# A change to a kernel

A Trainium2 kernel in raw Bass. Each change is traced through the code before it is run; then its result is given, and at the end why.

## The inputs

From the reference program:

~~~python
D_MODEL = 1024
BATCH = 1
SEQ = 256
DEPTH = 2
N_META = 16
N_EVEN = (DEPTH + 1) // 2
N_ODD = DEPTH // 2
EPS = 1e-6
CONV_CH = D_MODEL // 2
CONV_WIDTH = 31
SB_HEADS = 8
SB_HEAD_DIM = 64
SB_WIDTH = SB_HEADS * SB_HEAD_DIM
Q_BLOCK = 128
EVEN_IN = 2 * CONV_CH + 3 * SB_WIDTH
EVEN_MIX = CONV_CH + SB_WIDTH
LRU_WIDTH = 1408
LRU_BLOCKS = 16
LRU_BLOCK_DIM = LRU_WIDTH // LRU_BLOCKS
LRU_CONV_WIDTH = 4
LRU_C = 8.0
D_FF = 2688
N_EXPERTS = 8
TOP_K = 2
D_FF_EXPERT = 3584
kernel_name = 'hybrid_conv_stickbreak_rglru_moe'
_drawn_inputs = setup_inputs
def setup_inputs(seed: int = 0) -> dict:
    key = jax.random.key(seed)
    ks = list(jax.random.split(key, 40))
    D = D_MODEL
    PE, PO = N_EVEN, N_ODD
    def nrm(k, shape, scale):
        return scale * jax.random.normal(k, shape, jnp.float32)
    def gain(k, shape):
        return 1.0 + 0.05 * jax.random.normal(k, shape, jnp.float32)
    u = jax.random.uniform(ks[26], (PO, LRU_WIDTH), jnp.float32, 0.9, 0.999)
    p = u ** (1.0 / LRU_C)
    lru_lambda = jnp.log(p) - jnp.log1p(-p)
    return {
        'x': nrm(ks[0], (BATCH, SEQ, D), 1.0),
        'meta_tokens': nrm(ks[1], (N_META, D), 1.0),
        'mix_norm_even': gain(ks[2], (PE, D)),
        'w_in_even': nrm(ks[3], (PE, D, EVEN_IN), D ** -0.5),
        'conv_w': nrm(ks[4], (PE, CONV_WIDTH, CONV_CH), CONV_WIDTH ** -0.5),
        'conv_b': nrm(ks[5], (PE, CONV_CH), 0.01),
        'conv_ln_g': gain(ks[6], (PE, CONV_CH)),
        'conv_ln_b': nrm(ks[7], (PE, CONV_CH), 0.01),
        'q_norm_g': gain(ks[8], (PE, SB_HEAD_DIM)),
        'k_norm_g': gain(ks[9], (PE, SB_HEAD_DIM)),
        'w_out_even': nrm(ks[10], (PE, EVEN_MIX, D), EVEN_MIX ** -0.5),
        'ffn_norm_even': gain(ks[11], (PE, D)),
        'ffn_w_gate': nrm(ks[12], (PE, D, D_FF), D ** -0.5),
        'ffn_w_up': nrm(ks[13], (PE, D, D_FF), D ** -0.5),
        'ffn_w_down': nrm(ks[14], (PE, D_FF, D), D_FF ** -0.5),
        'mix_norm_odd': gain(ks[15], (PO, D)),
        'w_in_odd': nrm(ks[16], (PO, D, 2 * LRU_WIDTH), D ** -0.5),
        'lru_conv_w': nrm(ks[17], (PO, LRU_CONV_WIDTH, LRU_WIDTH), LRU_CONV_WIDTH ** -0.5),
        'lru_conv_b': nrm(ks[18], (PO, LRU_WIDTH), 0.01),
        'gate_r_w': nrm(ks[19], (PO, LRU_BLOCKS, LRU_BLOCK_DIM, LRU_BLOCK_DIM), LRU_BLOCK_DIM ** -0.5),
        'gate_r_b': nrm(ks[20], (PO, LRU_WIDTH), 0.01),
        'gate_i_w': nrm(ks[21], (PO, LRU_BLOCKS, LRU_BLOCK_DIM, LRU_BLOCK_DIM), LRU_BLOCK_DIM ** -0.5),
        'gate_i_b': nrm(ks[22], (PO, LRU_WIDTH), 0.01),
        'lru_lambda': lru_lambda,
        'w_out_odd': nrm(ks[23], (PO, LRU_WIDTH, D), LRU_WIDTH ** -0.5),
        'ffn_norm_odd': gain(ks[24], (PO, D)),
        'router_w': nrm(ks[25], (PO, D, N_EXPERTS), D ** -0.5),
        'moe_w_gate': nrm(ks[27], (PO, N_EXPERTS, D, D_FF_EXPERT), D ** -0.5),
        'moe_w_up': nrm(ks[28], (PO, N_EXPERTS, D, D_FF_EXPERT), D ** -0.5),
        'moe_w_down': nrm(ks[29], (PO, N_EXPERTS, D_FF_EXPERT, D), D_FF_EXPERT ** -0.5),
    }
def setup_inputs(seed=0):
    import zlib
    import numpy as np
    out = dict(_drawn_inputs(seed))
    spreads = {}
    factors = {'conv_ln_b': 3.759, 'q_norm_g': 2.806, 'gate_r_b': 31.391, 'gate_i_b': 8.0}
    for name, (base, spread) in spreads.items():
        noise = np.random.default_rng([zlib.crc32(name.encode()), seed]).standard_normal(out[name].shape)
        drawn = base * np.exp(spread * noise) if base else spread * noise
        out[name] = __import__('jax').numpy.asarray(drawn.astype(out[name].dtype))
    for name, factor in factors.items():
        out[name] = (out[name] * factor).astype(out[name].dtype)
    return out
~~~

## The kernel

This version passes the check below. Parts that the changes do not touch are left out, as marked.

~~~python
import numpy as np
import concourse.bass as bass
from concourse import mybir
from contextlib import ExitStack
F32 = mybir.dt.float32
F32R = mybir.dt.float32r
I32 = mybir.dt.int32
ALU = mybir.AluOpType
ACT = mybir.ActivationFunctionType
AX = mybir.AxisListType
D = 1024
SEQ = 256
META = 16
T = SEQ + META
KD = D // 128
EPS = 1e-6
CONV_CH = 512
CONV_W = 31
HEADS = 8
HD = 64
CT = CONV_CH // 128
# ... lines 22 to 35 left out
VEC = {}
# ... lines 37 to 42 left out
NVEC = _at
QSTART = (0, 128, 256)
# ... lines 45 to 55 left out
NCON = _at
RANK_OF_ITEM = (0, 4, 1, 5, 2, 6, 3, 7)
LARGE = 4
def shape_constants():
    c = np.zeros((128, NCON), np.float32)
    p = np.arange(128)[:, None]
    m = np.arange(128)[None, :]
    def put(name, a):
        c[:, CON[name][0]:CON[name][0] + CON[name][1]] = a
    put("ident", p == m)
    put("headblk", p // HD == m // HD)
    put("tri_ge", p >= m)
    put("tri_lt", p < m)
    put("iota", m)
    mask = np.zeros((128, NS), np.float32)
    for ch in range(3):
        key = KSTART[ch] + p
        query = np.arange(QSTART[ch], T)[None, :]
        mask[:, QOFF[ch]:QOFF[ch] + QCOUNT[ch]] = (key < query) & (key >= 128 * ch)
    put("mask", mask)
    put("negmask", -mask)
    e = np.arange(NE)
    put("tie", (e[None, :] < e[:, None]).reshape(1, -1))
    put("erow", e[None, :])
    put("first", 1000.0 * (e[None, :] == 0))
    put("turn_of", np.repeat(np.array(RANK_OF_ITEM[1:]), NE)[None, :])
    return c
# ... lines 83 to 85 left out
BAND_TILES = [(m, g, i) for ms in BAND_UNITS for m in ms for g in range(2) for i in band_inputs(m)]
def unit_table():
    units = []
    for c in range(2):
        units.append(("w_in_even", 256 * c, KD, 256))
        units.append(("w_in_even", CONV_CH + 256 * c, KD, 256))
    for c in range(4):
# ... lines 93 to 98 stand in the diff
        w = min(256, D_FF - 256 * c)
        units.append(("ffn_w_gate", 256 * c, KD, w))
        units.append(("ffn_w_up", 256 * c, KD, w))
    for c in range(4):
        for k0 in range(0, KF, 8):
            units.append(("ffn_w_down", (256 * c, k0), min(8, KF - k0), 256))
    for c in range((KL + 1) // 2):
        for base in (LRU, 0):
            units.append(("w_in_odd", base + 256 * c, KD, min(256, LRU - 256 * c)))
    at = 0
    for ms in BAND_UNITS:
        n = sum(2 * len(band_inputs(m)) for m in ms)
        units.append(("band", at, n, 128))
        at += n
    for k0 in range(0, KL, 2):
# ... lines 114 to 130 stand in the diff
WIDTH = 2048
PER_ITEM = 3 * sum(WIDTHS) * D // (128 * WIDTH)
assert PER_ITEM % MOE_RAW == 0 and PER_ITEM % HI == 0
# ... lines 134 to 139 left out
assert [m for ms in RECUR_AT.values() for m in ms] == list(range(KL))
# ... lines 141 to 154 left out
def trunk_kernel(nc, a, out):
    base = [(nc.sbuf_base + 63) // 64 * 64]
    ctx = ExitStack()
    def sb(name, shape, dt=F32):
        n = 4
        for s in shape[1:]:
            n *= s
        t = nc.alloc_sbuf_tensor_at(name, shape, dt, offset=base[0])
        base[0] += (n + 31) // 32 * 32
        return t
    with ctx:
# ... lines 166 to 168 left out
        whi = [sb(f"whi{i}", [128, WIDTH], F32R) for i in range(HI)]
        con = sb("con", [128, NCON])
        vec = sb("vec", [128, NVEC])
# ... lines 172 to 181 left out
        mix_hi = sb("mix_hi", [128, KD, T], F32R)
        mix_lo = sb("mix_lo", [128, KD, T], F32R)
        qf = sb("qf", [128, CT, T])
        kf = sb("kf", [128, CT, T])
        vf = sb("vf", [128, 3, 512])
# ... lines 187 to 193 stand in the diff
        ww = sb("ww", [128, 2, 2, NS])
        e_end = base[0]
# ... lines 196 to 226 left out
        gain = sb("gain", [128, D])
# ... lines 228 to 277 left out
        P = ctx.enter_context(nc.psum_tensor("P", [128, 8, 512], F32))
# ... lines 279 to 281 left out
        def v(name, i=0, n=1):
            o = VEC[name][0] + i
            return vec[:, o:o + n]
        def sem(name):
            return ctx.enter_context(nc.semaphore(name))
# ... lines 287 to 295 left out
        lo_ready = sem("lo_ready")
        unit_used = sem("unit_used")
        sq_ready, ss_ready, root_ready, nf_ready, nhi_ready, norm_ready = (
            sem(n) for n in ("sq_ready", "ss_ready", "root_ready", "nf_ready", "nhi_ready", "norm_ready"))
        dve_step = sem("dve_step")
        act_step = sem("act_step")
# ... lines 302 to 309 stand in the diff
        qk_ss, qk_root, qk_normed = (sem(n) for n in ("qk_ss", "qk_root", "qk_normed"))
        z_done, zm_ready, ln_ready, l_ready, r_done, wz_ready, wexp_ready, w_ready, pv_done = (
            sem(n) for n in ("z_done", "zm_ready", "ln_ready", "l_ready", "r_done", "wz_ready", "wexp_ready",
                             "w_ready", "pv_done"))
        attn_hi, attn_lo = sem("attn_hi"), sem("attn_lo")
# ... lines 315 to 339 left out
        view = {"w_in_even": km(a["w_in_even"][0]), "w_v": km(a["w_in_even"][0])[:, :, 2 * CONV_CH + 1024:EVEN_IN],
                "w_out_even": km(a["w_out_even"][0]), "ffn_w_gate": km(a["ffn_w_gate"][0]),
                "ffn_w_up": km(a["ffn_w_up"][0]), "ffn_w_down": km(a["ffn_w_down"][0]),
# ... lines 343 to 350 stand in the diff
                return view[name][:, at[1]:at[1] + k, at[0]:at[0] + w]
            return view[name][:, 0:k, at:at + w]
        def unit_width(u):
            return UNITS[u][2] * UNITS[u][3]
# ... lines 355 to 360 left out
        def lo(u):
            return raw_lo[u % RAW][:, :]
# ... lines 363 to 378 left out
        def _(sp):
# ... lines 380 to 382 left out
            sp.dma_start(vec[:, :], a["vec"]).then_inc(params_in, 16)
            for u in range(U_MOE):
                if u == 2:
                    sp.dma_start(con[:, :], a["con"]).then_inc(con_in, 16)
                if u >= RAW:
                    sp.wait_ge(unit_used, u - RAW + 1)
# ... lines 389 to 391 left out
            sp.wait_ge(unit_used, U_BAND)
            sp.dma_start(gain[:, :], a["gain"].to_broadcast([128, D])).then_inc(gain_in, 16)
# ... lines 394 to 397 left out
            def load_expert(i, e, first=False):
                def load(k, src, kk):
                    if first and k < 6:
                        sp.wait_ge(y_ready, KL)
                    elif first and k < MOE_RAW - 1:
                        sp.wait_ge(unit_used, U_MOE + (k - 6) - RAW + 1)
                    elif first and k == MOE_RAW - 1:
                        sp.wait_ge(unit_used, U_MOE)
                    else:
                        sp.wait_ge(unit_used, nth(i, PER_ITEM, U_MOE + k - MOE_RAW + 1))
# ... lines 408 to 436 left out
        @block.gpsimd
        def _(pool):
# ... lines 439 to 458 stand in the diff
                m0, n = ms[0], len(ms)
                pool.wait_ge(xb_lo_ready, len(BAND_UNITS))
                if j >= 1:
                    pool.wait_ge(xi_ready, j)
                pool.tensor_tensor(xbf[:, 0:n], xb_hi[:, m0:m0 + n].bitcast(F32), xb_lo[:, m0:m0 + n].bitcast(F32),
                                   ALU.add).then_inc(xi_sum, 1)
# ... lines 465 to 468 left out
        def _(act):
# ... lines 470 to 474 left out
            def split_hi(u):
                act.wait_ge(raw_full[u % RAW], 16 * (u // RAW + 1))
                if u >= HI:
                    act.wait_ge(unit_used, u - HI + 1)
                w = unit_width(u)
                act.activation(whi[u % HI][:, 0:w], raw[u % RAW][:, 0:w], ACT.Copy).then_inc(hi_ready, 1)
            def inverse_root(dst, total, n, ready):
                step(act.activation(dst, total, ACT.Ln, scale=1.0 / n, bias=eps[:, 0:1]))
                act.activation(dst, dst, ACT.Exp, scale=-0.5).then_inc(ready, 1)
# ... lines 484 to 487 left out
            def norm_high(n):
                act.wait_ge(ss_ready, n + 1)
                inverse_root(rs[:, 0], P[:, 7, 0:T], D, root_ready)
# ... lines 491 to 510 stand in the diff
                    if u == 3:
                        act.wait_ge(uin_ready, 1)
# ... lines 513 to 519 stand in the diff
                        act.activation(dst[:, c:c + 2], P[:, pair(u):pair(u) + 2, 0:T], ACT.Copy).then_inc(qk_copied, 1)
                        c = 2 * (u - U_Q)
                        act.activation(scr[:, c:c + 2, :], P[:, pair(u):pair(u) + 2, 0:T], ACT.Square)\
                            .then_inc(qk_squared, 1)
                    if u == U_V + 1:
                        act.wait_ge(unit_used, u + 1)
                        act.activation(vf[:, 0:2], P[:, 4:6, :], ACT.Copy)
                        act.activation(vf[:, 2], P[:, 0, :], ACT.Copy).then_inc(v_copied, 1)
                    if u >= U_K:
                        n = u - U_K
                        act.wait_ge(qk_ss, n + 1)
                        if n >= 1:
                            act.wait_ge(qk_normed, 2 * n)
# ... lines 533 to 540 stand in the diff
                    if u == U_OUT_E:
                        act.preload_act_table_set("natural_log_exp_and_others")
                    square_pair(1, u - U_OUT_E)
                    if u == U_FFN1 - 1:
                        norm_high(1)
                elif U_FFN1 <= u < U_FFN2 and (u - U_FFN1) % 2 == 1:
                    j = (u - U_FFN1) // 2
                    n = min(2, KF - 2 * j)
                    act.wait_ge(unit_used, u)
# ... lines 550 to 553 left out
                    act.activation(hid_hi[:, 2 * j:2 * j + n], fh[:, 0:n], ACT.Copy).then_inc(ffn_hi, 1)
                elif U_FFN2 <= u < U_IN_O and (u - U_FFN2) % 3 == 2:
# ... lines 556 to 558 left out
                    if u == U_IN_O - 1:
                        norm_high(2)
                        step(act.activation(sp_t[:, 0], v("lam", 0, KL), ACT.Abs))
                        act.activation(sp_t[:, 0], sp_t[:, 0], ACT.Exp, scale=-1.0).then_inc(lam_exp, 1)
                elif U_IN_O <= u < U_BAND:
# ... lines 564 to 570 left out
                    if (u - U_IN_O) % 2 == 0:
                        act.wait_ge(xb_ready, (j + 1) * LRU_CONV * 2 if n == 2 else KL * LRU_CONV)
                        act.activation(xb_hi[:, 2 * j:2 * j + n], xbf[:, 0:n], ACT.Copy).then_inc(xb_hi_ready, 1)
                    else:
                        act.wait_ge(unit_used, u + 1)
                        act.activation(gg[:, 2 * j:2 * j + n], P[:, pair(u):pair(u) + n, 0:SEQ], ACT.Gelu_apprx_tanh)\
                            .then_inc(gelu_ready, 1)
                elif U_BAND <= u < U_OUT_O:
                    j = u - U_BAND
                    act.wait_ge(unit_used, u + 1)
# ... lines 581 to 597 left out
            def attention():
                def log_part(p):
# ... lines 600 to 603 left out
                    step(act.activation(lx[:, b], zm[:, b], ACT.Abs))
                    step(act.activation(lx[:, b], lx[:, b], ACT.Exp, scale=-1.0))
# ... lines 606 to 617 stand in the diff
                            act.activation(scr[:, c], cacc[:, c], ACT.Square).then_inc(xsq_ready, 1)
                    act.wait_ge(wz_ready, p + 1)
# ... lines 620 to 622 left out
                    if p + 2 < HEADS // 2:
# ... lines 624 to 628 left out
                for c in range(CT):
# ... lines 630 to 633 left out
                    act.activation(mix_hi[:, c], uin[:, c], ACT.Copy).then_inc(ln_hi, 1)
                high(HEADS // 2 - 1)
            def decays(j0, j1):
                act.wait_ge(tanh_ready, j1)
                for j in range(j0, j1):
                    for m in BAND_UNITS[j]:
                        act.activation(rg[:, m], rg[:, m], ACT.Exp, scale=c8n[:, m:m + 1]).then_inc(decay_ready, 1)
# ... lines 641 to 643 left out
            def y_high(m):
                act.wait_ge(y_ready, m + 1)
                act.activation(xb_hi[:, m, 0:SEQ], tt[:, m, META:T], ACT.Copy).then_inc(y_hi_ready, 1)
# ... lines 647 to 650 left out
                    act.wait_ge(h_in[c // 2], 16)
                square_pair(0, c)
# ... lines 653 to 659 stand in the diff
            def split_item_hi(i, k):
                u = U_MOE + k
                act.wait_ge(moe_full[k % MOE_RAW], nth(i, 16 * (PER_ITEM // MOE_RAW), 16 * (k // MOE_RAW + 1)))
                act.wait_ge(unit_used, nth(i, PER_ITEM, u - HI + 1))
                act.activation(whi[u % HI][:, :], moe_raw[k % MOE_RAW][:, :], ACT.Copy).then_inc(hi_ready, 1)
            split_item_hi(0, 0)
            split_item_hi(0, 1)
            act.wait_ge(unit_used, U_MOE)
# ... lines 668 to 675 left out
            for c in range(2):
                act.activation(ex[:, c], lg[:, c], ACT.Exp, bias=st[:, 8 + c:9 + c]).then_inc(lexp_ready, 1)
            split_item_hi(0, 3)
            def xe_high(n, small):
# ... lines 680 to 682 left out
                act.activation(xe_hi[:, :, 0:w], x[:, :, 0:w], ACT.Copy).then_inc(xe_hi_ready, 1)
            xe_high(0, False)
            def finish(i):
                act.wait_ge(unit_used, nth(i, PER_ITEM, U_MOE + PER_ITEM))
                act.activation(ys[:, :].rearrange("p (b n) -> p b n", b=2), P[:, 4:6, :], ACT.Copy).then_inc(ys_ready, 1)
            def used(i, k):
                act.wait_ge(unit_used, nth(i, PER_ITEM, U_MOE + k + 1))
            def turn_high(i, s):
                act.wait_ge(turned, nth(i, STEPS, s + 1))
                act.activation(ht_hi[:, 0:WIDTHS[s]], turn_banks(s), ACT.Copy).then_inc(ht_hi_ready, 1)
            def sel_turned(i):
                act.wait_ge(selt_done, nth(i, 1, 1))
                act.activation(sel_t[:, :], P[:, 7, 0:2 * CHUNK], ACT.Copy).then_inc(selt_ready, 1)
# ... lines 696 to 719 left out
            def folded_high(i, s):
                act.wait_ge(h_ready, nth(i, STEPS, s + 1))
                n = WIDTHS[s] // 128
                act.activation(ht_hi[:, 0:128 * n].rearrange("p (j t) -> p j t", j=n)[:, :, 0:SMALL],
                               h_t_f[:, 0:SMALL * n].rearrange("p (j t) -> p j t", j=n), ACT.Copy).then_inc(ht_hi_ready, 1)
            def small(i, b):
                for k in range(PER_ITEM):
# ... lines 727 to 730 left out
                    for s in range(STEPS):
                        n = WIDTHS[s] // 128
                        if done == u_unit(s) - 1:
                            used(i, done)
                            act.wait_ge(turned, nth(i, STEPS, s))
                            act.activation(by_partition(silu, n), in_order(wide(0, s), n), ACT.Copy).then_inc(g_copied, 1)
# ... lines 737 to 740 left out
                        if done == u_unit(s) + n_units(s) - 1:
                            used(i, done)
                            act.wait_ge(turned, nth(i, STEPS, s))
                            act.activation(by_partition(hb, n), in_order(wide(2, s), n), ACT.Copy).then_inc(u_copied, 1)
# ... lines 745 to 761 left out
        def _(dve):
# ... lines 763 to 767 left out
            def split_lo(u):
                dve.wait_ge(hi_ready, u + 1)
                w = unit_width(u)
                dve.tensor_tensor(lo(u)[:, 0:w], raw[u % RAW][:, 0:w], whi[u % HI][:, 0:w].bitcast(F32),
                                  ALU.subtract).then_inc(lo_ready, 1)
            def inverse(dst, src, n, ready, at):
                dve.tensor_scalar(dst, src, 1.0 / n, EPS, ALU.mult, ALU.add).then_inc(ready, 1)
                dve.wait_ge(ready, at + 1)
                dve.reciprocal(dst, dst).then_inc(ready, 1)
            def norm_low(n):
                g = ("mix_norm_even", "ffn_norm_even", "mix_norm_odd")[n]
                dve.wait_ge(root_ready, n + 1)
                for c in range(5):
# ... lines 781 to 784 left out
                    if c >= 1:
                        p = slice(2 * c - 2, 2 * c)
                        dve.wait_ge(nf_ready, KD * n + 2 * c)
                        dve.wait_ge(nhi_ready, 4 * n + c)
                        dve.tensor_tensor(hn_lo[:, p], scr[:, p], hn_hi[:, p].bitcast(F32), ALU.subtract)\
# ... lines 790 to 806 stand in the diff
                    dve.wait_ge(sig_ready, c + 1)
                    dve.tensor_tensor(uin[:, 2 * c:2 * c + 2], P[:, pair(u - 1):pair(u - 1) + 2, 0:T], sg[:, :, :],
# ... lines 809 to 815 stand in the diff
                    if u == U_V + 1:
                        attention()
                elif U_OUT_E <= u < U_FFN1:
                    m = 2 * (u - U_OUT_E)
                    dve.wait_ge(unit_used, u + 1)
                    dve.tensor_tensor(h[:, m:m + 2], P[:, pair(u):pair(u) + 2, 0:T], h[:, m:m + 2], ALU.add)\
                        .then_inc(added_e, 1)
                    if u == U_FFN1 - 1:
                        dve.wait_ge(added_e, 4)
                        norm_low(1)
                elif U_FFN1 <= u < U_FFN2 and (u - U_FFN1) % 2 == 1:
                    j = (u - U_FFN1) // 2
                    n = min(2, KF - 2 * j)
                    dve.wait_ge(unit_used, u + 1)
# ... lines 830 to 836 left out
                    dve.tensor_tensor(hid_lo[:, 2 * j:2 * j + n], fh[:, 0:n],
                                      hid_hi[:, 2 * j:2 * j + n].bitcast(F32), ALU.subtract).then_inc(ffn_lo, 1)
                elif U_FFN2 <= u < U_IN_O and (u - U_FFN2) % 3 == 2:
                    c = (u - U_FFN2) // 3
                    b = 2 * (c % 3)
                    dve.wait_ge(unit_used, u + 1)
# ... lines 843 to 852 left out
            def qk_norm(n):
                x, g = (qf, "q_g") if n < 2 else (kf, "k_g")
                dve.wait_ge(qk_root, n + 1)
# ... lines 856 to 859 left out
            def attention():
# ... lines 861 to 870 left out
                def log_not(p):
# ... lines 872 to 876 left out
                    step(dve.scalar_tensor_tensor(out=ll[:, b], in0=zm[:, b], scalar=0.0, in1=lx[:, b],
                                                  op0=ALU.max, op1=ALU.add))
# ... lines 879 to 886 stand in the diff
                masked(0)
                masked(1)
                conv(CONV_PER_PAIR)
                log_not(0)
                for p in range(HEADS // 2):
                    if p + 1 < HEADS // 2:
                        log_not(p + 1)
                    if p < HEADS // 2 - 1:
# ... lines 895 to 900 stand in the diff
                        masked(p + 2)
                    if p >= 1:
                        attn_low(p - 1)
                dve.wait_ge(var_root, 1)
                dve.wait_ge(xc_ready, CT)
                for c in range(CT + 1):
                    if c < CT:
                        dve.tensor_tensor(cacc[:, c], cacc[:, c], rs[:, 0], ALU.mult).then_inc(ln_scaled, 1)
                    if c >= 1:
                        dve.wait_ge(ln_hi, c)
                        dve.tensor_tensor(mix_lo[:, c - 1], uin[:, c - 1], mix_hi[:, c - 1].bitcast(F32),
                                          ALU.subtract).then_inc(ln_lo, 1)
# ... lines 913 to 919 stand in the diff
                dve.wait_ge(lam_exp, 1)
                step(dve.tensor_scalar(s, x, 2.0, None, ALU.add))
# ... lines 922 to 925 left out
                step(dve.tensor_scalar(q, s2, 1.0 / 21, 1.0 / 19, ALU.mult, ALU.add))
# ... lines 927 to 937 left out
            def lru_conv(u):
                j = (u - U_IN_O) // 2
                n = min(2, KL - 2 * j)
                dve.wait_ge(unit_used, u + 1)
# ... lines 942 to 957 left out
                dve.tensor_tensor(xb_lo[:, 2 * j:2 * j + n], xbf[:, 0:n], xb_hi[:, 2 * j:2 * j + n].bitcast(F32),
                                  ALU.subtract).then_inc(xb_lo_ready, 1)
            def recurrence(tiles):
                for m in tiles:
# ... lines 962 to 967 left out
                    step(dve.tensor_tensor_scan(tt[:, m], rg[:, m], ig[:, m], 0.0, ALU.mult, ALU.add))
# ... lines 969 to 974 left out
                    y_low(KL - 1)
            def y_low(m):
# ... lines 977 to 987 stand in the diff
            def split_item_lo(i, k):
                u = U_MOE + k
                dve.wait_ge(hi_ready, nth(i, PER_ITEM, u + 1))
                dve.tensor_tensor(moe_lo(k), moe_raw[k % MOE_RAW][:, :], whi[u % HI][:, :].bitcast(F32),
                                  ALU.subtract).then_inc(lo_ready, 1)
            split_item_lo(0, 0)
            dve.wait_ge(unit_used, U_MOE)
            dve.wait_ge(h_tok_ready, 2)
            for c in range(2):
                dve.tensor_tensor(acc[:, c].rearrange("p (b n) -> p b n", b=2), P[:, 4 + 2 * c:6 + 2 * c, :],
                                  h_tok[:, c].rearrange("p (b n) -> p b n", b=2), ALU.add).then_inc(h2_ready, 1)
# ... lines 999 to 1105 left out
            def xe_low(n, small):
                dve.wait_ge(xe_hi_ready, nth(n, 1, 1))
                x = P[:, 6:8, :].rearrange("p b (k t) -> p (b k) t", t=CHUNK)
                if small:
                    dve.tensor_tensor(xe_hi[:, :, SMALL:CHUNK], x[:, :, SMALL:CHUNK], xe_hi[:, :, 0:SMALL].bitcast(F32),
                                      ALU.subtract).then_inc(xe_ready, 1)
                else:
                    dve.tensor_tensor(xe_lo[:, :, :], x, xe_hi[:, :, :].bitcast(F32), ALU.subtract).then_inc(xe_ready, 1)
# ... lines 1114 to 1118 left out
            def finish_add(i):
                for n in range(4):
# ... lines 1121 to 1123 left out
                    dve.scalar_tensor_tensor(out=part, in0=P[:, scatter_bank(n), :],
                                             scalar=item_gate[:, c, bass.ds(nth(i, 1, 0), 1)], in1=part,
                                             op0=ALU.mult, op1=ALU.add).then_inc(acc_added, 1)
# ... lines 1127 to 1133 left out
            def large(i, first, next_small):
                for k in range(PER_ITEM):
# ... lines 1136 to 1150 left out
                    for s in range(STEPS):
                        if s >= 1 and done == u_unit(s) - 1:
                            turn_low(i, s - 1)
                        if done == u_unit(s) + n_units(s) - 1:
                            dve.wait_ge(unit_used, nth(i, PER_ITEM, U_MOE + done + 1))
# ... lines 1156 to 1170 left out
            def folded_low(i, s):
# ... lines 1172 to 1175 left out
                dve.tensor_tensor(pair_of[:, :, SMALL:2 * SMALL], h_t_f[:, 0:SMALL * n].rearrange("p (j t) -> p j t", j=n),
                                  pair_of[:, :, 0:SMALL].bitcast(F32), ALU.subtract).then_inc(ht_ready, 1)
# ... lines 1178 to 1206 left out
        def _(pe):
            def three(dst, w_hi, w_lo, x_hi, x_lo, start, stop, weights_move=False):
                for n, (w, x) in enumerate(((w_hi, x_hi), (w_hi, x_lo), (w_lo, x_hi))):
                    lhs, rhs = (x, w) if weights_move else (w, x)
                    last = pe.matmul(dst, lhs, rhs, start=start and n == 0, stop=stop and n == 2)
                return last
            def features(u, x_hi, x_lo, bank, k0=0, start=True, stop=True, cols=slice(0, T), norm=None):
                k, w = UNITS[u][2], UNITS[u][3]
                pe.wait_ge(lo_ready, u + 1)
                n = cols.stop - cols.start
                for m in range(w // 128):
                    for kk in range(k):
                        at = kk * w + m * 128
# ... lines 1220 to 1224 left out
                last.then_inc(unit_used, 1)
# ... lines 1226 to 1231 left out
            def head_sums(n):
# ... lines 1233 to 1235 left out
                else:
                    pe.wait_ge(qk_root, n)
# ... lines 1238 to 1254 left out
            for u in (U_V, U_V + 1):
                pe.wait_ge(lo_ready, u + 1)
# ... lines 1257 to 1263 left out
                last.then_inc(unit_used, 1)
# ... lines 1265 to 1267 left out
            def scores(p):
# ... lines 1269 to 1271 left out
                for hd in range(2):
                    r = slice(HD * hd, HD * hd + HD)
                    for c in range(3):
                        last = pe.matmul(P[:, 2 * (p % 2) + hd, QOFF[c]:QOFF[c] + QCOUNT[c]],
# ... lines 1276 to 1281 stand in the diff
                    pe.wait_ge(wz_ready, p)
                for hd in range(2):
                    for c in range(3):
                        for o in range(c, 3):
                            skip = QSTART[o] - QSTART[c]
                            last = pe.matmul(P[:, 4 + hd, QOFF[c] + skip:QOFF[c] + QCOUNT[c]],
                                             cst("tri_ge") if o == c else ones[:, :],
                                             ll[:, p % 2, hd, QOFF[o]:QOFF[o] + QCOUNT[o]], start=o == c, stop=o == 2)
# ... lines 1290 to 1307 stand in the diff
            def conv_variance():
                for c in range(CT):
                    pe.wait_ge(xsq_ready, c + 1)
                    last = pe.matmul(P[:, 1, 0:T], ones[:, :], scr[:, c], start=c == 0, stop=c == CT - 1)
# ... lines 1312 to 1317 stand in the diff
                if p == HEADS // 2 - 1:
# ... lines 1319 to 1324 stand in the diff
                    values(p - 1)
            pe.wait_ge(ln_lo, CT)
            pe.wait_ge(attn_lo, CT)
            for u in range(U_OUT_E, U_FFN1):
                if u == U_OUT_E + 3:
                    pe.wait_ge(added_e, 1)
                features(u, mix_hi, mix_lo, pair(u))
                if u > U_OUT_E:
                    norm_sums(1, u - U_OUT_E - 1)
            norm_sums(1, 3)
            for u in range(U_FFN1, U_FFN2):
                j = (u - U_FFN1) // 2
                if u - 3 >= U_FFN1:
                    pe.wait_ge(ffn_h, (u - 3 - U_FFN1) // 2 + 1)
# ... lines 1339 to 1371 left out
            for u in range(U_BAND, U_OUT_O):
                j = u - U_BAND
                pe.wait_ge(xb_lo_ready, 2 if j == 0 else (KL + 1) // 2)
                pe.wait_ge(lo_ready, u + 1)
                if j >= 2:
                    pe.wait_ge(gates_ready, j - 1)
                at = 0
# ... lines 1379 to 1386 left out
                last.then_inc(unit_used, 1)
            pe.wait_ge(gates_ready, len(BAND_UNITS) - 1)
            for u in range(U_OUT_O, U_MOE):
                pe.wait_ge(lo_ready, u + 1)
                for kk in range(UNITS[u][2]):
                    m = 2 * (u - U_OUT_O) + kk
                    pe.wait_ge(y_lo_ready, m + 1)
                    for c in range(2):
                        for half in range(2):
                            at = D * kk + 512 * half
# ... lines 1397 to 1399 left out
                last.then_inc(unit_used, 1)
# ... lines 1401 to 1429 left out
            def taken(i, k):
                pe.wait_ge(lo_ready, nth(i, PER_ITEM, U_MOE + k + 1))
# ... lines 1432 to 1445 left out
            def large_in(i, unit, s, bank):
                kk_n = KD // n_units(s)
                for q in range(n_units(s)):
# ... lines 1449 to 1455 left out
                    last.then_inc(unit_used, 1)
# ... lines 1457 to 1466 left out
            def large_down(i, s):
                pe.wait_ge(ht_ready, nth(i, STEPS, s + 1))
                for q in range(n_units(s)):
# ... lines 1470 to 1478 left out
                    last.then_inc(unit_used, 1)
# ... lines 1480 to 1501 left out
            def small_in(i, unit, s, bank, between=None):
                kk_n = KD // n_units(s)
                for q in range(n_units(s)):
# ... lines 1505 to 1512 left out
                    last.then_inc(unit_used, 1)
# ... lines 1514 to 1525 left out
            def small_down(i, s):
                pe.wait_ge(ht_ready, nth(i, STEPS, s + 1))
                for q in range(n_units(s)):
# ... lines 1529 to 1535 left out
                    last.then_inc(unit_used, 1)
# ... lines 1537 to 1570 left out
def kernel(**inputs):
# ... lines 1572 to 1575 left out
    vecs = np.zeros((128, NVEC), np.float32)
    def put(name, value):
        at, n = VEC[name]
# ... lines 1579 to 1583 left out
    put("conv_b", _tiles(x["conv_b"][0]))
# ... lines 1585 to 1593 left out
    put("router", x["router_w"][0].reshape(KD, 128, NE).transpose(1, 0, 2).reshape(128, -1))
    band = np.zeros((128, len(BAND_TILES) * 128), np.float32)
    full = []
    for name in ("gate_r_w", "gate_i_w"):
        w = np.zeros((LRU, LRU), np.float32)
        for b in range(LRU // LRU_BLOCK):
            s = slice(LRU_BLOCK * b, LRU_BLOCK * (b + 1))
            w[s, s] = x[name][0, b]
# ... lines 1602 to 1609 stand in the diff
    nc = _bacc.Bacc("TRN2", target_bir_lowering=False, num_devices=1, dynamic_dma_scratch_size=2048)
    a = {name: nc.dram_tensor(f"in_{name}", arr.shape, mybir.dt.from_np(arr.dtype), kind="ExternalInput").ap()
# ... lines 1612 to 1616 left out
~~~

## The check

Each version is built for the chip and then run in the instruction-level simulator with its race detector on. The run must end, and the outputs must be finite and agree with the reference within bounds. A version can fail by a data race, a semaphore race, a deadlock, NaN or inf, wrong values, a read of memory that it has not written, or a refusal by the build. The simulator fills memory that was never written with NaN and refuses most reads of bytes that still belong to an earlier tile.

## Change 1, to the kernel above

~~~diff
--- before.py
+++ after.py
@@ -93,6 +93,8 @@
         units.append(("w_in_even", 2 * CONV_CH + 256 * c, KD, 256))
     units.append(("w_v", 0, KD // 2, 512))
     units.append(("w_v", KD // 2, KD // 2, 512))
+    for at in range(0, CONV_W, 16):
+        units.append(("diag", at, min(16, CONV_W - at), 128))
     for c in range(4):
         units.append(("w_out_even", 256 * c, KD, 256))
     for c in range((KF + 1) // 2):
@@ -114,17 +116,17 @@
         units.append(("w_out_odd", k0, min(2, KL - k0), D))
     return units
 UNITS = unit_table()
-U_CONV, U_Q, U_K, U_V, U_OUT_E = 0, 4, 6, 8, 10
-U_FFN1 = 14
+U_CONV, U_Q, U_K, U_V, U_DIAG, U_OUT_E = 0, 4, 6, 8, 10, 12
+U_FFN1 = U_OUT_E + 4
 U_FFN2 = U_FFN1 + 2 * ((KF + 1) // 2)
 U_IN_O = U_FFN2 + 12
 U_BAND = U_IN_O + 2 * ((KL + 1) // 2)
 U_OUT_O = U_BAND + len(BAND_UNITS)
 U_MOE = U_OUT_O + (KL + 1) // 2
 assert U_MOE == len(UNITS)
-PRODUCTS_PER_UNIT, CONV_PER_UNIT = 7, 7
-PRODUCTS_PER_PAIR, CONV_PER_PAIR = 12, 8
-PROD = 4
+CONV_PE = CT - 1
+CONV_PER_UNIT, CONV_PER_PAIR = 9, 10
+PAD = CONV_W - 1
 RAW = 7
 MOE_RAW = 14
 HI = 6
@@ -187,7 +189,8 @@
         uin = sb("uin", [128, CT, T])
         cacc = sb("cacc", [128, CT, T])
         sg = sb("sg", [128, 2, T])
-        prod = sb("prod", [128, PROD, T])
+        upad_hi = sb("upad_hi", [128, PAD + T], F32R)
+        upad_lo = sb("upad_lo", [128, PAD + T], F32R)
         zm = sb("zm", [128, 2, 2, NS])
         lx = sb("lx", [128, 2, 2, NS])
         ll = sb("ll", [128, 2, 2, NS])
@@ -302,8 +305,8 @@
         sig_ready = sem("sig_ready")
         uin_ready = sem("uin_ready")
         conv_step = sem("conv_step")
-        prod_ready = sem("prod_ready")
-        pool_conv = sem("pool_conv")
+        pad_set, upad_hi_ready, upad_lo_ready, conv_copied = (
+            sem(n) for n in ("pad_set", "upad_hi_ready", "upad_lo_ready", "conv_copied"))
         qk_copied = sem("qk_copied")
         qk_squared = sem("qk_squared")
         v_copied = sem("v_copied")
@@ -343,8 +346,8 @@
                 "w_in_odd": km(a["w_in_odd"][0]), "w_out_odd": km(a["w_out_odd"][0])}
         def unit_source(u):
             name, at, k, w = UNITS[u]
-            if name == "band":
-                return a["band"][:, at * 128:(at + k) * 128].rearrange("p (k m) -> p k m", m=128)
+            if name in ("band", "diag"):
+                return a[name][:, at * 128:(at + k) * 128].rearrange("p (k m) -> p k m", m=128)
             if name in ("w_v", "w_out_odd"):
                 return view[name][:, at:at + k, :]
             if name == "ffn_w_down":
@@ -439,20 +442,7 @@
             pool.memset(ones[:, :], 1.0).then_inc(ones_set, 1)
             pool.memset(eps[:, :], EPS).then_inc(ones_set, 1)
             pool.wait_ge(con_in, 16)
-            def sums(x0, x1):
-                for x in range(x0, x1):
-                    n, c = x // 2 + 1, 2 + x % 2
-                    pool.wait_ge(prod_ready, x + 3)
-                    if x >= 2:
-                        pool.wait_ge(pool_conv, x - 1)
-                    pool.tensor_tensor(cacc[:, c, n:T], cacc[:, c, n:T], prod[:, x % PROD, 0:T - n], ALU.add)\
-                        .then_inc(pool_conv, 1)
-            made = [min(PRODUCTS_PER_UNIT * (U_OUT_E - U_Q) + PRODUCTS_PER_PAIR * p, 2 * CONV_W) - 2
-                    for p in range(HEADS // 2)] + [2 * (CONV_W - 1)]
-            assert made[-2] == made[-1]
-            sums(0, made[0])
             for p in range(HEADS // 2):
-                sums(made[p], made[p + 1])
                 pool.wait_ge(wexp_ready, p + 1)
                 pool.tensor_tensor(ww[:, p % 2], ww[:, p % 2], both(cst("mask")), ALU.mult).then_inc(w_ready, 1)
             for j, ms in enumerate(BAND_UNITS):
@@ -491,20 +481,6 @@
                 for c in range(4):
                     act.wait_ge(nf_ready, KD * n + 2 * c + 2)
                     act.activation(hn_hi[:, 2 * c:2 * c + 2], scr[:, 2 * c:2 * c + 2], ACT.Copy).then_inc(nhi_ready, 1)
-            products_at = [0]
-            def products(n):
-                for x in range(products_at[0], min(products_at[0] + n, 2 * CONV_W)):
-                    s, c = x // 2, 2 + x % 2
-                    w = v("conv_w", (CONV_W - 1 - s) * CT + c)
-                    if s == 0:
-                        act.activation(cacc[:, c], uin[:, c], ACT.Identity, scale=w, bias=v("conv_b", c))\
-                            .then_inc(prod_ready, 1)
-                    else:
-                        if x - 2 >= PROD:
-                            act.wait_ge(pool_conv, x - 2 - PROD + 1)
-                        act.activation(prod[:, (x - 2) % PROD, 0:T - s], uin[:, c, 0:T - s], ACT.Copy, scale=w)\
-                            .then_inc(prod_ready, 1)
-                products_at[0] = min(products_at[0] + n, 2 * CONV_W)
             def after(u):
                 if u in (1, 3):
                     act.wait_ge(unit_used, u + 1)
@@ -513,7 +489,7 @@
                     act.activation(sg[:, :, :], P[:, pair(u):pair(u) + 2, 0:T], ACT.Sigmoid).then_inc(sig_ready, 1)
                     if u == 3:
                         act.preload_act_table_set("natural_log_exp_and_others")
-                elif U_Q <= u < U_OUT_E:
+                elif U_Q <= u < U_DIAG:
                     if u < U_V:
                         dst, c = (qf if u < U_K else kf), 2 * ((u - U_Q) % 2)
                         act.wait_ge(unit_used, u + 1)
@@ -533,8 +509,8 @@
                         inverse_root(rs[:, :, :], P[:, 6:8, 0:T], HD, qk_root)
                     if u == U_Q:
                         act.wait_ge(uin_ready, 2)
+                        act.activation(upad_hi[:, PAD:PAD + T], uin[:, CONV_PE], ACT.Copy).then_inc(upad_hi_ready, 1)
                         act.wait_ge(params_in, 16)
-                    products(PRODUCTS_PER_UNIT)
                     if u == U_V + 1:
                         attention()
                 elif U_OUT_E <= u < U_FFN1:
@@ -606,12 +582,18 @@
                     act.activation(lx[:, b], lx[:, b], ACT.Ln, bias=1.0).then_inc(ln_ready, 1)
                 def high(p):
                     act.wait_ge(pv_done, p + 1)
-                    act.activation(mix_hi[:, CT + p], P[:, 6 + p % 2, 0:T], ACT.Copy).then_inc(attn_hi, 1)
+                    act.activation(mix_hi[:, CT + p], P[:, 6, 0:T], ACT.Copy).then_inc(attn_hi, 1)
                 log_part(0)
                 log_part(1)
                 for p in range(HEADS // 2):
-                    if p < HEADS // 2 - 1:
-                        products(PRODUCTS_PER_PAIR)
+                    if p == 0:
+                        split_hi(U_OUT_E)
+                    elif p == 1:
+                        act.wait_ge(unit_used, U_OUT_E)
+                        act.activation(cacc[:, CONV_PE], P[:, 7, 0:T], ACT.Identity, bias=v("conv_b", CONV_PE))\
+                            .then_inc(conv_copied, 1)
+                    elif p == 2:
+                        split_hi(U_OUT_E + 1)
                     else:
                         for c in range(CT):
                             act.wait_ge(xc_ready, c + 1)
@@ -653,7 +635,7 @@
             split_hi(0)
             norm_high(0)
             for u in range(U_MOE):
-                if u >= 1:
+                if u >= 1 and u not in (U_OUT_E, U_OUT_E + 1):
                     split_hi(u)
                 if u >= 2:
                     after(u - 2)
@@ -790,17 +772,17 @@
                             .then_inc(norm_ready, 1)
             conv_at = [0]
             def conv(n):
-                for x in range(conv_at[0], min(conv_at[0] + n, 2 * CONV_W)):
-                    s, c = x // 2, x % 2
+                for x in range(conv_at[0], min(conv_at[0] + n, CONV_PE * CONV_W)):
+                    s, c = x // CONV_PE, x % CONV_PE
                     w = v("conv_w", (CONV_W - 1 - s) * CT + c)
                     if s == 0:
                         dve.tensor_scalar(cacc[:, c], uin[:, c], w, v("conv_b", c), ALU.mult, ALU.add)\
                             .then_inc(conv_step, 1)
                     else:
-                        dve.wait_ge(conv_step, x - 1)
+                        dve.wait_ge(conv_step, x - CONV_PE + 1)
                         dve.scalar_tensor_tensor(out=cacc[:, c, s:T], in0=uin[:, c, 0:T - s], scalar=w,
                                                  in1=cacc[:, c, s:T], op0=ALU.mult, op1=ALU.add).then_inc(conv_step, 1)
-                conv_at[0] = min(conv_at[0] + n, 2 * CONV_W)
+                conv_at[0] = min(conv_at[0] + n, CONV_PE * CONV_W)
             def after(u):
                 if u in (1, 3):
                     c = u // 2
@@ -809,7 +791,11 @@
                                       ALU.mult).then_inc(uin_ready, 1)
                     if u == 3:
                         dve.wait_ge(uin_ready, 2)
-                elif U_Q <= u < U_OUT_E:
+                elif U_Q <= u < U_DIAG:
+                    if u == U_Q:
+                        dve.wait_ge(upad_hi_ready, 1)
+                        dve.tensor_tensor(upad_lo[:, PAD:PAD + T], uin[:, CONV_PE], upad_hi[:, PAD:PAD + T].bitcast(F32),
+                                          ALU.subtract).then_inc(upad_lo_ready, 1)
                     if u >= U_K:
                         qk_norm(u - U_K)
                     conv(CONV_PER_UNIT)
@@ -879,8 +865,8 @@
                     dve.tensor_tensor(ll[:, b], ll[:, b], both(cst("negmask")), ALU.mult).then_inc(l_ready, 1)
                 def centre():
                     dve.wait_ge(mean_done, 1)
-                    dve.wait_ge(conv_step, 2 * CONV_W)
-                    dve.wait_ge(pool_conv, 2 * (CONV_W - 1))
+                    dve.wait_ge(conv_step, CONV_PE * CONV_W)
+                    dve.wait_ge(conv_copied, 1)
                     for c in range(CT):
                         dve.scalar_tensor_tensor(out=cacc[:, c], in0=P[:, 0, 0:T], scalar=-1.0 / CONV_CH,
                                                  in1=cacc[:, c], op0=ALU.mult, op1=ALU.add).then_inc(xc_ready, 1)
@@ -895,6 +881,8 @@
                         conv(CONV_PER_PAIR)
                     else:
                         centre()
+                    if p in (0, 2):
+                        split_lo(U_OUT_E + p // 2)
                     dve.wait_ge(r_done, p + 1)
                     dve.tensor_tensor(zm[:, p % 2], P[:, 4:6, 0:NS], zm[:, p % 2], ALU.add).then_inc(wz_ready, 1)
                     if p + 2 < HEADS // 2:
@@ -913,7 +901,7 @@
                 attn_low(HEADS // 2 - 1)
             def attn_low(j):
                 dve.wait_ge(attn_hi, j + 1)
-                dve.tensor_tensor(mix_lo[:, CT + j], P[:, 6 + j % 2, 0:T], mix_hi[:, CT + j].bitcast(F32),
+                dve.tensor_tensor(mix_lo[:, CT + j], P[:, 6, 0:T], mix_hi[:, CT + j].bitcast(F32),
                                   ALU.subtract).then_inc(attn_lo, 1)
             def decay_rates():
                 x, s, s2, q = (sp_t[:, n] for n in range(4))
@@ -977,11 +965,13 @@
                 dve.wait_ge(y_hi_ready, m + 1)
                 dve.tensor_tensor(xb_lo[:, m, 0:SEQ], tt[:, m, META:T], xb_hi[:, m, 0:SEQ].bitcast(F32),
                                   ALU.subtract).then_inc(y_lo_ready, 1)
+            dve.memset(upad_hi[:, 0:PAD].bitcast(F32), 0.0).then_inc(pad_set, 1)
+            dve.memset(upad_lo[:, 0:PAD].bitcast(F32), 0.0).then_inc(pad_set, 1)
             dve.wait_ge(params_in, 16)
             split_lo(0)
             norm_low(0)
             for u in range(U_MOE):
-                if u >= 1:
+                if u >= 1 and u not in (U_OUT_E, U_OUT_E + 1):
                     split_lo(u)
                 if u >= 2:
                     after(u - 2)
@@ -1276,6 +1266,18 @@
                                          kf[r, p, KSTART[c]:KSTART[c] + 128], qf[r, p, QSTART[c]:T],
                                          start=True, stop=True)
                 last.then_inc(z_done, 1)
+            def taps(u):
+                if u == U_DIAG:
+                    pe.wait_ge(pad_set, 2)
+                    pe.wait_ge(upad_lo_ready, 1)
+                    pe.wait_ge(qk_root, 4)
+                pe.wait_ge(lo_ready, u + 1)
+                at, n, w = UNITS[u][1:]
+                for j in range(n):
+                    x = slice(PAD - at - j, PAD - at - j + T)
+                    last = three(P[:, 7, 0:T], whi[u % HI][:, w * j:w * j + w], lo(u)[:, w * j:w * j + w],
+                                 upad_hi[:, x], upad_lo[:, x], at + j == 0, at + j == CONV_W - 1)
+                last.then_inc(unit_used, 1)
             def later(p):
                 pe.wait_ge(l_ready, p + 1)
                 if p >= 1:
@@ -1290,18 +1292,18 @@
                 last.then_inc(r_done, 1)
             def values(p):
                 pe.wait_ge(w_ready, p + 1)
-                if p >= 2:
-                    pe.wait_ge(attn_lo, p - 1)
+                if p >= 1:
+                    pe.wait_ge(attn_lo, p)
                 for hd in range(2):
                     r = slice(HD * hd, HD * hd + HD)
                     for c in range(3):
-                        last = pe.matmul(P[r, 6 + p % 2, QSTART[c]:T], vf[:, c, HD * (2 * p + hd):HD * (2 * p + hd + 1)],
+                        last = pe.matmul(P[r, 6, QSTART[c]:T], vf[:, c, HD * (2 * p + hd):HD * (2 * p + hd + 1)],
                                          ww[:, p % 2, hd, QOFF[c]:QOFF[c] + QCOUNT[c]], start=c == 0, stop=c == 2)
                 last.then_inc(pv_done, 1)
             def conv_mean():
                 pe.wait_ge(zm_ready, HEADS // 2 - 1)
-                pe.wait_ge(conv_step, 2 * CONV_W)
-                pe.wait_ge(pool_conv, 2 * (CONV_W - 1))
+                pe.wait_ge(conv_step, CONV_PE * CONV_W)
+                pe.wait_ge(conv_copied, 1)
                 for c in range(CT):
                     last = pe.matmul(P[:, 0, 0:T], ones[:, :], cacc[:, c], start=c == 0, stop=c == CT - 1)
                 last.then_inc(mean_done, 1)
@@ -1312,6 +1314,7 @@
                 last.then_inc(var_done, 1)
             scores(0)
             scores(1)
+            taps(U_DIAG)
             for p in range(HEADS // 2 + 1):
                 if p + 2 < HEADS // 2:
                     scores(p + 2)
@@ -1319,6 +1322,8 @@
                     conv_mean()
                 if p < HEADS // 2:
                     later(p)
+                if p == 0:
+                    taps(U_DIAG + 1)
                 if p == HEADS // 2 - 1:
                     conv_variance()
                 if p >= 1:
@@ -1602,8 +1607,11 @@
         full.append(w)
     for n, (m, g, i) in enumerate(BAND_TILES):
         band[:, 128 * n:128 * n + 128] = full[g][128 * i:128 * i + 128, 128 * m:128 * m + 128]
+    diag = np.zeros((128, CONV_W, 128), np.float32)
+    for tap in range(CONV_W):
+        np.fill_diagonal(diag[:, tap], x["conv_w"][0, CONV_W - 1 - tap, 128 * CONV_PE:128 * CONV_PE + 128])
     arrays = {"h_t": np.ascontiguousarray(tokens.T.reshape(KD, 128, T).transpose(1, 0, 2).reshape(128, KD * T)),
-              "con": shape_constants(), "vec": vecs, "band": band, "gain": x["ffn_norm_odd"]}
+              "con": shape_constants(), "vec": vecs, "band": band, "diag": diag.reshape(128, -1), "gain": x["ffn_norm_odd"]}
     for name in ("w_in_even", "w_out_even", "ffn_w_gate", "ffn_w_up", "ffn_w_down", "w_in_odd", "w_out_odd",
                  "moe_w_gate", "moe_w_up", "moe_w_down"):
         arrays[name] = np.ascontiguousarray(x[name])
~~~

### Trace

1. Hunks in order.
- `unit_table`: two "diag" units, (0, 16, 128) and (16, 15, 128).
- Constants: U_DIAG 10, U_OUT_E 12, U_FFN1 16, CONV_PE 3, PAD 30, 9 and 10 conv steps per call.
- SBUF: `prod` out; `upad_hi`, `upad_lo` [128, 302] F32R in.
- Semaphores: `prod_ready`, `pool_conv` out; `pad_set`, `upad_hi_ready`, `upad_lo_ready`, `conv_copied` in.
- `unit_source`: "diag" sliced like "band".
- pool: `sums` removed.
- act: `products` removed; `upad_hi` copy at U_Q; `high` reads bank 6; `split_hi(12)`, bank 7 to `cacc[:, 3]` and `split_hi(13)` placed in `attention`; main loop skips 12, 13.
- dve: `conv` over 3 tiles; `upad_lo`; `centre` waits; `split_lo(12)`, `split_lo(13)` in `attention`; `attn_low` bank 6; two memsets; loop skips 12, 13.
- pe: `taps` into bank 7; `values` bank 6; `conv_mean` waits; `taps(10)`, `taps(11)`.
- host: `diag` array.

2. Shapes and space. Unit widths 16·128 = 2048 and 15·128 = 1920 fit WIDTH 2048. `prod` held 4·272·4 = 4352 bytes; the two pads take 1208 rounded to 1216 each, 2432. Space shrinks. Semaphores grow by two.

3. Arithmetic of `taps`. Tap s = at + j reads `slice(30 - s, 302 - s)`: output t gets `uin[t - s]`, zero for t < s. The weight is `conv_w[30 - s]`, as in dve `conv`. s = 0 reads 30:302, s = 30 reads 0:272, both in bounds. `start` only at s = 0, `stop` at s = 30; 272 columns fit a bank. `diag[:, tap]` is a view, so `fill_diagonal` lands in `diag`. The bias joins in the ACT copy.

4. Does another group clear bank 7 between `taps(10)` and `taps(11)`? The Trainium skill, "PSUM — Partial Sum Buffer", states that a first matmul clears written-bits only in its own bank. Between them stand `scores(2)` (banks 0, 1) and `later(0)` (banks 4, 5). The group stays intact. The last earlier readers of bank 7: the `Ln` in `inverse_root(rs, P[:, 6:8], ...)`, completed by `step` before `qk_root`; `pe.wait_ge(qk_root, 4)` covers n = 3. `qk_norm` multiplies by `rs`; its body is left out.

5. Pads. Columns 0:30: dve memsets, `pad_set` 2, waited in `taps(10)`. Columns 30:302: act writes `upad_hi` after `uin_ready` 2; dve waits `upad_hi_ready` 1, writes `upad_lo`; pe waits `upad_lo_ready` 1, which chains to both. All 302 columns are written before the first read. Whether the region up to `e_end` overlays a buffer live at kernel start lies in left-out lines.

6. Operand legality of the pads. `three` feeds `upad_hi[:, x]` and `upad_lo[:, x]` to the matmul as F32R. Every other hi or lo buffer in the printed code is written through its F32R view, and `.bitcast(F32)` appears only on reads. Here the memsets write `upad_hi[:, 0:PAD].bitcast(F32)`: an F32 write into bytes consumed as F32R. Also, the moving operand starts at element 30 − s, odd for odd s, so 4-byte but not 8-byte aligned. The Trainium skill, "SBUF — State Buffer", requires only a start at a multiple of the element size, which holds. On an F32-typed producer for an F32R matmul operand the Trainium skill does not say; the value 0.0 is exact either way. This stays an open risk of refusal, not shown by printed lines.

7. dve `conv` counts. Total 93. `after(4..9)`: 6·9 = 54; `attention` prologue 64; p = 0, 1, 2: 74, 84, 93 (capped). `centre` at p = 3 and `conv_mean` wait 93: reached. Wait `x - 2`: x = 3 waits 1 (x = 0 done), x = 92 waits 90 (x = 89, same tile). Tile 2 of `uin` is covered by `dve.wait_ge(uin_ready, 2)` in `after(3)`.

8. Unit order. `after(9)` runs at loop u = 11, after `split_hi(10)`, `split_hi(11)`; `attention` then issues 12, 13; the loop skips both and resumes with `after(10)`, `after(11)` (no branch), then `split_hi(14)`. `hi_ready` and `lo_ready` stay in unit order. pe raises `unit_used` for 8, 9, `taps(10)`, `taps(11)`, then 12: in order. `split_hi(11)` needs `unit_used` 6 and the load of 11 needs 5, both before attention.

9. Deadlock test, p = 0. `split_hi(12)` needs `unit_used` 7, load needs 6: met. dve `split_lo(12)` waits `hi_ready` 13; act reaches it after `log_part(1)`, needing `masked(1)` only. p = 1: act waits `unit_used` 12, that is `taps(11)`, which follows `later(0)` (`l_ready` 1) and `scores(2)`; that needs banks 0, 1 freed by `masked(0)`, done in the prologue. `taps(10)` needs `qk_root` 4, raised in act `after(9)` before `attention`. p = 2: `split_hi(13)` needs `unit_used` 8; act arrives after its p = 1 trip, which needs `wz_ready` 2, issued in dve p = 1. dve `split_lo(13)` at p = 2 follows `log_not(3)`, needing `log_part(3)` from act p = 1 and `masked(3)` from dve p = 1. No cycle.

10. Bank 6 alone for `values`. `values(p)` waits `attn_lo` p; `attn_low(p - 1)` waits `attn_hi` p, so both readers finish, one after the other. pe order: `later(2)`, `values(1)`, `conv_mean`, `later(3)`, `conv_variance`, `values(2)`, `values(3)`. `values(1)` needs `attn_low(0)` at the end of dve p = 1, needing `high(0)`; its call inside the loop is left out, the final `high(3)` suggests `high(p - 1)` in trip p. Then `high(0)` needs `values(0)`, before `later(2)`: fine. `values(2)` needs `attn_low(1)`, end of dve p = 2, needing `high(1)` in act p = 2 after `wz_ready` 3 and `values(1)`: fine. `values(3)` needs `attn_low(2)`, end of dve p = 3, needing `high(2)` and `values(2)`, behind `conv_variance`, whose squares come first in act p = 3. `centre` needs `conv_mean`, behind `values(1)`, already met. Where the `var_root` step sits against `high(2)` does not block, since `conv_variance` precedes `values(2)`.

11. `cacc[:, 3]` and bank 7 afterwards. Written once by act after `unit_used` 12; read by `conv_mean` and `centre`, both waiting `conv_copied` 1. The next bank 7 writer, `norm_sums(1, ...)`, follows `conv_mean` on pe. The copy runs while pe may write bank 6, another bank.

12. Removed waits. `pool_conv` and `prod_ready` guarded `prod` and `cacc[:, 2:4]` only; tile 2 is now under `conv_step`. act keeps `params_in` 16 for `conv_b`. `uin` overwritten later follows `ln_scaled`, after `centre`. Slots: unit 12 uses `whi[0]`, raw 5; unit 13 `whi[1]`, raw 6; `taps` reads `whi[4]`, `whi[5]`, raw 3, 4, reused by units 16, 17 only after `unit_used` 11, 12.

13. Weighing. Counts, order and banks close on printed lines. The riskiest new access among them is pe reopening bank 7, closed by `pe.wait_ge(qk_root, 4)`. Unsettled: the F32-view memsets and odd starts of F32R operands at build time, and an unseen overlay under the early memsets. None is shown by printed lines, so a pass is forecast, with refusal by the build the nearest alternative.

Verdict before the run: it passes the check (chance of passing: 52 in 100).

### Result

The version passed the check.

## Why change 1 passed

A near version failed with a data race:

~~~text
PsumBankConflict: PSUM bank conflict (core 0): Activation READ(P) and the earlier PE WRITE(P) both use PSUM bank 7, partitions 0-31, and nothing orders them: the earlier instruction is PE instruction #595 and engine Activation is only synchronized with PE instructions through #550.
Prior Instruction I-6041 :  PE Matmult out=[dt.float32@P_set+3584:[[4096, 128], [1, 272]]] in=[dt.float32r@upad_hi_86_set:[[302, 128], [1, 272]], dt.float32r@raw_lo4_60_set+1792:[[2048, 128], [1, 128]]] start_tensor_calc=False stop_tensor_calc=True tile_size=(128, 128) tile_position=(0, 0)  update:S[unit_used]++1
[cut]
~~~

From that version to this one:

~~~diff
--- before.py
+++ after.py
@@ -306,6 +306,6 @@
         uin_ready = sem("uin_ready")
         conv_step = sem("conv_step")
-        pad_set, upad_hi_ready, upad_lo_ready, conv_done, conv_copied = (
-            sem(n) for n in ("pad_set", "upad_hi_ready", "upad_lo_ready", "conv_done", "conv_copied"))
+        pad_set, upad_hi_ready, upad_lo_ready, conv_copied = (
+            sem(n) for n in ("pad_set", "upad_hi_ready", "upad_lo_ready", "conv_copied"))
         qk_copied = sem("qk_copied")
         qk_squared = sem("qk_squared")
@@ -590,5 +590,5 @@
                         split_hi(U_OUT_E)
                     elif p == 1:
-                        act.wait_ge(conv_done, 1)
+                        act.wait_ge(unit_used, U_OUT_E)
                         act.activation(cacc[:, CONV_PE], P[:, 7, 0:T], ACT.Identity, bias=v("conv_b", CONV_PE))\
                             .then_inc(conv_copied, 1)
@@ -1279,6 +1279,4 @@
                                  upad_hi[:, x], upad_lo[:, x], at + j == 0, at + j == CONV_W - 1)
                 last.then_inc(unit_used, 1)
-                if u == U_OUT_E - 1:
-                    pe.nop().then_inc(conv_done, 1)
             def later(p):
                 pe.wait_ge(l_ready, p + 1)
~~~

The most exposed new access is the ScalarE copy of the finished convolution out of bank 7: `act.activation(cacc[:, CONV_PE], P[:, 7, 0:T], ...)`. It is guarded by `act.wait_ge(unit_used, U_OUT_E)`, a wait for 12. The twelfth increment (units 0 to 11) is `last.then_inc(unit_used, 1)` in `taps(11)`, attached to the final matmul itself.

The near version waited on `conv_done`, raised by `pe.nop().then_inc(conv_done, 1)`. The Trainium skill, "PSUM — Partial Sum Buffer", gives the rule: a nop runs on the sequencer and waits only for dispatch, so its increment is no completion signal; the increment belongs on the producing matmul.

The message fits. The prior instruction I-6041 writes offset 3584 = 7·512, bank 7, reads `raw_lo4` (11 % 7 = 4) at 1792 = 14·128, tap 16 + 14 = 30, has `stop_tensor_calc=True` and updates `unit_used`: the last matmul of `taps(11)`. The reader is named only as Activation READ(P); the `cacc` copy is the one read of bank 7 whose wait differs between the two versions. Activation was synchronized through #550, the write is #595: 45 = 15 taps · 3 matmuls, all of `taps(11)`. By the same page, such an overlap on a chip raises a collision and can read wrong data (not run).

The trace in hindsight. The forecast was right. Steps 8, 9 and 11 decided it: `unit_used` 12 is raised by `taps(11)` and precedes the bank 7 copy. The trace never checked that the increment sits on the matmul, and step 13 ranked the reopening of bank 7 as riskiest instead. Step 11, "`cacc[:, 3]` … Written once by act", is false: `centre` and the `ln_scaled` multiply rewrite it. Step 12 is wrong on the raw slots: units 16 and 17 reuse `whi[4]` and `whi[5]`, but raw 3 and 4 are reused by units 17 and 18 (17 % 7 = 3, 18 % 7 = 4), whose loads wait for the same counts, 11 and 12. Step 10 guessed the call of `high` inside the loop; steps 9 and 11 leaned on left-out waits of `scores` and the body of `norm_sums`. The pass settles, for build and simulator only, step 6's doubts on F32-view memsets and odd starts, and step 5's overlay.

To carry over. When a change adds a ScalarE or VectorE read of a PSUM bank after a new matmul group, check that the awaited count is reached by an increment attached to the group's last matmul or a later one, or to an explicit drain behind it, not to a trailing nop with no wait or drain before it.
